# A change to a kernel

A Trainium2 kernel in raw Bass. Each change is traced through the code before it is run; then its result is given, and at the end why.

## The inputs

From the reference program:

~~~python
D_MODEL = 1024
BATCH = 1
SEQ = 256
DEPTH = 1
HEAD_DIM = 64
D_MIX = D_MODEL
MOBA_HEADS = 8
MOBA_BLOCK = 256
MOBA_TOPK = 3
DIFF_HEADS = 4
DIFF_V_DIM = 2 * HEAD_DIM
Q_BLOCK = 128
MOBA_W = MOBA_HEADS * HEAD_DIM
DIFF_QK_W = DIFF_HEADS * 2 * HEAD_DIM
DIFF_V_W = DIFF_HEADS * DIFF_V_DIM
PROJ_COLS = 3 * MOBA_W + 2 * DIFF_QK_W + DIFF_V_W
SPLITS = (MOBA_W, 2 * MOBA_W, 3 * MOBA_W, 3 * MOBA_W + DIFF_QK_W, 3 * MOBA_W + 2 * DIFF_QK_W)
PEER_HEADS = 8
PEER_N_KEYS = 128
PEER_N_EXPERTS = PEER_N_KEYS * PEER_N_KEYS
PEER_D_QUERY = 256
PEER_D_HALF = PEER_D_QUERY // 2
PEER_TOPK = 16
PEER_CHUNK = 128
RMS_EPS = 1e-6
kernel_name = 'hybrid_moba_diffattn_peer_layer'
_drawn_inputs = setup_inputs
def setup_inputs(seed: int = 0) -> dict:
    key = jax.random.key(seed)
    ks = jax.random.split(key, 13)
    f32 = jnp.float32
    def nrm(k, shape, scale):
        return jax.random.normal(k, shape, f32) * scale
    def gain(k, shape):
        return 1.0 + 0.02 * jax.random.normal(k, shape, f32)
    return {
        'x': nrm(ks[0], (BATCH, SEQ, D_MODEL), 1.0),
        'norm1_g': gain(ks[1], (DEPTH, D_MODEL)),
        'w_in': nrm(ks[2], (DEPTH, D_MODEL, PROJ_COLS), D_MODEL ** -0.5),
        'moba_qk_norm_g': gain(ks[3], (DEPTH, 2, HEAD_DIM)),
        'diff_qk_norm_g': gain(ks[4], (DEPTH, 2, HEAD_DIM)),
        'diff_lambda': nrm(ks[5], (DEPTH, 4, HEAD_DIM), 0.1),
        'diff_subln_g': gain(ks[6], (DEPTH, DIFF_V_DIM)),
        'w_out': nrm(ks[7], (DEPTH, D_MIX, D_MODEL), D_MIX ** -0.5),
        'norm2_g': gain(ks[8], (DEPTH, D_MODEL)),
        'peer_w_query': nrm(ks[9], (DEPTH, D_MODEL, PEER_HEADS * PEER_D_QUERY), D_MODEL ** -0.5),
        'peer_sub_keys': nrm(ks[10], (DEPTH, PEER_HEADS, 2, PEER_N_KEYS, PEER_D_HALF), PEER_D_HALF ** -0.5),
        'peer_u': nrm(ks[11], (DEPTH, PEER_N_EXPERTS, D_MODEL), D_MODEL ** -0.5),
        'peer_v': nrm(ks[12], (DEPTH, PEER_N_EXPERTS, D_MODEL), 0.3),
    }
def setup_inputs(seed=0):
    import zlib
    import numpy as np
    out = dict(_drawn_inputs(seed))
    spreads = {}
    factors = {'moba_qk_norm_g': 5.768, 'diff_qk_norm_g': 3.136, 'diff_subln_g': 3.366, 'norm2_g': 3.195}
    for name, (base, spread) in spreads.items():
        noise = np.random.default_rng([zlib.crc32(name.encode()), seed]).standard_normal(out[name].shape)
        drawn = base * np.exp(spread * noise) if base else spread * noise
        out[name] = __import__('jax').numpy.asarray(drawn.astype(out[name].dtype))
    for name, factor in factors.items():
        out[name] = (out[name] * factor).astype(out[name].dtype)
    return out
~~~

## The kernel

This version passes the check below. Parts that the changes do not touch are left out, as marked.

~~~python
import math
from contextlib import ExitStack
import concourse.bass as bass
from concourse import mybir
F32 = mybir.dt.float32
F32R = mybir.dt.float32r
U32 = mybir.dt.uint32
BF16 = mybir.dt.bfloat16
ALU = mybir.AluOpType
ACT = mybir.ActivationFunctionType
AX = mybir.AxisListType
P = 128
SEQ = 256
D = 1024
HALVES = SEQ // P
KD = D // P
HEAD = 64
MOBA_HEADS = 8
DIFF_HEADS = 4
COLS = 512
TOPK = 16
PEER_HEADS = 8
N_KEYS = 128
HP = PEER_HEADS * 2
EPS = 1e-6
LAM_INIT = 0.8 - 0.6 * math.exp(-0.3 * 0)
MASKED = -1.0e30
REMOVED = -3.0e38
W_LOADS = 4
W_PARTS = 3
CHUNK = 4 * COLS
PROJ_CHUNKS = 12
SBUF_END = 229344
CAND_ROWS = 17
BLOCK_ORDER = [3, 4, 0, 1, 5, 2]
QK_TURN = {0: 0, 1: 1, 2: 2, 3: 3}
QK_TENSOR = [2, 3, 0, 1]
INSTANCES = MOBA_HEADS + 2 * DIFF_HEADS
U_RING = 10
V_RING = 9
DIAG_RING = 8
GROUP = 4
LAG = 8
ADDED_ROWS = (245, 247, 249, 251, 253, 254)
UNITS = HALVES * PEER_HEADS
GATHERS = UNITS * TOPK
GROUPS = GATHERS // GROUP
UNIT_GROUPS = TOPK // GROUP
SBUF_X_GROUPS = 3
PROBS = 9
PROBS_BANK = [2, 2, 3, 5, 5, 0, 1, 0, 1]
MIXES_READY = {0: 1, 3: 2, 4: 3}
MIX_AFTER = {0: 0, 4: 1, 6: 4}
D_VALUES = [1, 5]
M_VALUES = [3, 9]
M_EXPS = [4, 12]
SK_BANK = [5, 7, 7, 5]
G1, G2, GQK, GSUB = 0, 8, 16, 20
N_GAINS = 21
def layer(nc, x, norm1_g, w_in, moba_g, diff_g, diff_lambda, subln_g, w_out, norm2_g, w_query, sub_keys,
          peer_u, peer_v, out):
    keep = ExitStack()
    base = (nc.sbuf_base + 31) // 32 * 32
    class Region:
        def __init__(self, at, end=None):
            self.at = at
            self.end = end
        def put(self, name, shape, dt=F32):
            t = nc.alloc_sbuf_tensor_at(name, shape, dt, offset=self.at)
            size = 2 if dt == BF16 else 4
            for n in shape[1:]:
                size *= n
            self.at += (size + 31) // 32 * 32
            assert self.end is None or self.at <= self.end
            return t
    whole = Region(base)
    ident = whole.put("ident", [P, P])
    gains = whole.put("gains", [P, N_GAINS])
    g2_row = whole.put("g2_row", [P, D])
# ... lines 80 to 82 left out
    tiny = {}
# ... lines 84 to 87 left out
        tiny[name] = whole.put("t_" + name, [P, n])
# ... lines 89 to 107 left out
    def block_of(size):
        at = whole.at
        whole.at += size
        assert whole.at <= SBUF_END
        return at
    K = 1024
# ... lines 114 to 138 left out
    squares = Region(sq_at).put("squares", [P, 2, COLS])
    skT = Region(skt_at).put("skT", [P, HP, N_KEYS])
    scaled = Region(scaled_at).put("scaled", [P, HALVES, D])
# ... lines 142 to 153 left out
    featT = [Region(normed_at).put("featT0", [P, KD, P]), Region(xn_at + 4 * K).put("featT1", [P, KD, P])]
# ... lines 155 to 166 left out
    with keep:
        xg = keep.enter_context(nc.psum_tensor("xg", [P, 2, COLS], F32))
        ps = [xg[:, 0, :], xg[:, 1, :]]
        ps += [keep.enter_context(nc.psum_tensor(f"bank{i}", [P, COLS], F32)) for i in range(2, 8)]
        def sem(name):
            return keep.enter_context(nc.semaphore(name))
        x_loaded = [sem(f"x_loaded{h}") for h in range(HALVES)]
        gains_loaded = sem("gains_loaded")
# ... lines 175 to 178 left out
        g2_loaded = sem("g2_loaded")
# ... lines 180 to 189 left out
        ssq_done = sem("ssq_done")
# ... lines 191 to 226 left out
        x2_done = sem("x2_done")
        rstd2_ready = sem("rstd2_ready")
        x2_scaled = sem("x2_scaled")
        featT_done = sem("featT_done")
        featT_ready = [sem("featT_ready_low"), sem("featT_ready_high")]
        xg_ready = sem("xg_ready")
# ... lines 233 to 236 left out
        scores_ready = sem("scores_ready")
# ... lines 238 to 246 left out
        y_ready = [sem(f"y_ready{h}") for h in range(HALVES)]
        def y_bank(h, c):
            return 6 + h - 2 * c
        def query_event(e):
            return divmod(e, HP)
        def multiplied(n):
            return n - sum(r < n for r in ADDED_ROWS)
        def need(eng, s, value):
            if not isinstance(value, int) or value > 0:
                eng.wait_ge(s, value)
        def w_source(j):
            if j >= PROJ_CHUNKS:
                kh, c = divmod(j - PROJ_CHUNKS, 2)
                m, kh = w_out, 1 - kh
            else:
                w, kh = divmod(j, 2)
                m, c = w_in, BLOCK_ORDER[w]
            return m[0, kh * COLS:(kh + 1) * COLS, c * COLS:(c + 1) * COLS].rearrange("(k p) n -> p k n", p=P)
        def instance(n):
            if n < MOBA_HEADS:
                return 0, n // 2, HEAD * (n % 2)
            i, j = divmod(n - MOBA_HEADS, 2)
            return 1, i, HEAD * j
        def batch(b):
            h, at = (0, b) if b < 4 else (1, b - 4)
            wide = 4 // (h + 1)
            pair, r = divmod(at, 2)
            diff = pair < DIFF_HEADS // wide
            first = MOBA_HEADS + 2 * wide * pair + r if diff else 2 * (wide * pair - DIFF_HEADS) + r
            return h, wide, diff, first
        def batch_bank(b):
            return b % 2 + (2 if b < 4 else 0)
        def columns(b):
            h, wide, _, first = batch(b)
            c = h * INSTANCES + first
            return slice(c, c + 2 * wide - 1, 2)
        def soft_cols(b):
            h, wide, _, _ = batch(b)
            return [slice(t * (h + 1) * P, (t + 1) * (h + 1) * P) for t in range(wide)]
        def normalise(eng, q):
            eng.tensor_tensor(normed[:, q % 2, :].rearrange("p (h d) -> p h d", d=HEAD),
                              qk_raw[:, q % 2, :].rearrange("p (h d) -> p h d", d=HEAD),
                              tiny["qk_rs"][:, 8 * q:8 * q + 8].unsqueeze(2).to_broadcast([P, 8, HEAD]), ALU.mult)\
               .then_inc(normed_ready, 1)
        def group_bank(w, h):
            return h + 2 if w == 0 else h
        block = keep.enter_context(nc.Block())
        @block.sync
        def _(sp):
            for h in range(HALVES):
                sp.dma_start(x_sb[:, h, :], x[0, h * P:(h + 1) * P, :]).then_inc(x_loaded[h], 16)
            for j in range(PROJ_CHUNKS + 4):
                if j >= W_LOADS:
                    sp.wait_ge(w_lo_done, j - W_LOADS + 1)
                sp.dma_start(w_raw[:, j % W_LOADS, :].rearrange("p (k n) -> p k n", k=4), w_source(j))\
                  .then_inc(w_loaded[j % W_LOADS], 16)
                if j == 0:
                    rows = [(G1, KD, norm1_g[0].rearrange("(r c) -> r c", c=P)), (G2, KD, norm2_g[0].rearrange("(r c) -> r c", c=P)),
                            (GSUB, 1, subln_g)]
                    for r, n, src in rows:
                        sp.dma_start(gain_rows[r:r + n, :], src).then_inc(gains_loaded, 16)
                    for r, src in ((GQK, moba_g[0]), (GQK + 2, diff_g[0])):
                        for c in range(2):
                            sp.dma_start(gain_rows[r:r + 2, c * HEAD:(c + 1) * HEAD], src).then_inc(gains_loaded, 16)
                    sp.dma_start(lam_in[:, :], diff_lambda.rearrange("a b c -> a (b c)").to_broadcast([P, 4 * HEAD]))\
                      .then_inc(lam_loaded, 16)
                if j == 3:
                    sp.dma_start(g2_row[:, :], norm2_g.to_broadcast([P, D])).then_inc(g2_loaded, 16)
                if j == 5:
                    sp.dma_start(sk_nat[:, :, :], sub_keys[0].rearrange("h a n d -> n (h a) d")).then_inc(sk_loaded, 16)
            def query_weights(i):
                sp.dma_start(wq[i][:, :, :], w_query[0, :, i * 256:(i + 1) * 256].rearrange("(k p) n -> p k n", p=P))\
                  .then_inc(wq_loaded[i], 16)
# ... lines 320 to 324 left out
            query_weights(3)
            sp.wait_ge(x2_done, 4)
            for i in range(4, PEER_HEADS):
                query_weights(i)
            sp.wait_ge(y_ready[0], 2)
            sp.dma_start(out[0, 0:P, :], y_rows[0][:, :]).then_inc(stored, 16)
            for c in range(2):
                sp.wait_ge(y_ready[1], c + 1)
                sp.dma_start(out[0, P:SEQ, c * COLS:(c + 1) * COLS], y_rows[1][:, c * COLS:(c + 1) * COLS]).then_inc(stored, 16)
            sp.wait_ge(stored, 16 * 3)
        @block.gpsimd
        def _(pool):
# ... lines 337 to 344 left out
            for h in range(MOBA_HEADS - 1, -1, -1):
                if h == 0:
                    pool.wait_ge(pool_step, 2 + MOBA_HEADS - 1)
                pool.tensor_scalar(bias_t[:, h, :], dist[:, :], 2.0 ** -(h + 1), None, ALU.mult).then_inc(pool_step, 1)
            pool.wait_ge(pool_step, 2 + MOBA_HEADS)
            pool.affine_select(out=bias_t[:, :, :], in_=bias_t[:, :, :], compare_op=ALU.is_ge, fill=MASKED,
# ... lines 351 to 358 left out
            def gather_u(n):
                u, s = divmod(n, TOPK)
                need(pool, u_used, n - U_RING + 1)
                pool.indirect_dma_start(u_rows[n % U_RING][:, :], None, peer_u[0],
                                        bass.IndirectOffsetOnAxis(ap=expert[:, u, s:s + 1], axis=0))\
                    .then_inc(u_landed[n % U_RING], 16)
            def gather_v(n):
                u, s = divmod(n, TOPK)
                if n - V_RING in ADDED_ROWS:
                    pool.wait_ge(v_added, ADDED_ROWS.index(n - V_RING) + 1)
                else:
                    need(pool, v_used, multiplied(n - V_RING + 1))
                pool.indirect_dma_start(v_rows[n % V_RING][:, :], None, peer_v[0],
                                        bass.IndirectOffsetOnAxis(ap=expert[:, u, s:s + 1], axis=0))\
                    .then_inc(v_landed[n % V_RING], 16)
# ... lines 374 to 391 left out
        def _(act):
            act.wait_ge(ident_ready, 1)
            act.activation(tiny["unused"][:, :], ident[:, 0:2], ACT.Sqrt)
            for h in range(HALVES):
                act.wait_ge(x_loaded[h], 16)
                act.activation(scaled[:, h, :], x_sb[:, h, :], ACT.Square, accum_out=tiny["ssq"][:, h:h + 1])\
                   .then_inc(ssq_done, 1)
            def w_upper(j):
                act.wait_ge(w_loaded[j % W_LOADS], 16 * (j // W_LOADS + 1))
                need(act, w_used, j - W_PARTS + 1)
                act.activation(w_hi[:, j % W_PARTS, :, :].rearrange("p k n -> p (k n)"), w_raw[:, j % W_LOADS, :], ACT.Copy)\
                   .then_inc(w_hi_done, 1)
# ... lines 404 to 406 left out
            act.wait_ge(gainsT_done, 1)
            act.activation(gains[:, :], ps[0][:, 0:N_GAINS], ACT.Copy).then_inc(gains_ready, 1)
            act.wait_ge(gains_ready, 1)
            act.activation(gains[:, GQK:GQK + 3:2], gains[:, GQK:GQK + 3:2], ACT.Copy, scale=HEAD ** -0.5)\
# ... lines 411 to 422 left out
            def group_copy(w, h):
                if h == 0:
                    act.wait_ge(proj_done, w + 1)
                else:
                    act.wait_ge(w_used, 2 * w + 2)
                if w in QK_TURN:
                    need(act, normed_ready, 2 * QK_TURN[w] + h - 1)
                    to = qk_raw[:, h, :]
                else:
                    to = v_sb[:, 5 - w, h, :]
                act.activation(to, ps[group_bank(w, h)][:, :], ACT.Copy).then_inc(copied, 1)
            def qkT_evac(q):
                b, h = QK_TENSOR[q // 2], q % 2
                act.wait_ge(qkT_done, q + 1)
                to = qt[h][:, b // 2, :, :] if b % 2 == 0 else kt[:, b // 2, :, h * P:(h + 1) * P]
                act.activation(to, ps[4 + h][:, :].rearrange("p (b t) -> p b t", b=4), ACT.Copy,
                               scale=gains[:, GQK + b:GQK + b + 1]).then_inc(qkT_ready, 1)
            def skT_evac(j):
                act.wait_ge(skT_done, j + 1)
                act.activation(skT[:, 4 * j:4 * j + 4, :], ps[SK_BANK[j]][:, :].rearrange("p (a n) -> p a n", a=4), ACT.Copy)\
                   .then_inc(skT_ready, 1)
            def exponentials(b):
                h, wide, diff, first = batch(b)
                act.wait_ge(nmax_ready, b + 1)
                for t, cols in enumerate(soft_cols(b)):
                    c = h * INSTANCES + first + 2 * t
                    ins = act.activation(soft[:, b % 4, cols], soft[:, b % 4, cols], ACT.Exp,
                                         bias=tiny["nmax"][:, c:c + 1], accum_out=tiny["sums"][:, c:c + 1])
                ins.then_inc(exp_done, 1)
            def probs_evac(s):
                act.wait_ge(probsT_done, s + 1)
                need(act, values_done, s - 1)
                act.activation(probsT[:, s % 2, :], ps[PROBS_BANK[s]][:, :], ACT.Copy).then_inc(probsT_ready, 1)
            def d_squares(h):
                act.wait_ge(values_done, D_VALUES[h])
                act.activation(scaled[:, h, 0:COLS], ps[7][:, :], ACT.Square).then_inc(d_sq_done, 1)
            def d_deviation(h):
                act.wait_ge(d_ms_ready, h + 1)
                act.activation(tiny["d_sd"][:, 4 * h:4 * h + 4], tiny["d_ms"][:, 4 * h:4 * h + 4], ACT.Sqrt).then_inc(d_sd_ready, 1)
            def mixT_evac(h, kh):
                act.wait_ge(mixT_done, 2 * h + 2 - kh)
                act.activation(mixT[h][:, 4 * kh:4 * kh + 4, :].rearrange("p k t -> p (k t)"), ps[5 + 2 * kh][:, :], ACT.Copy,
                               scale=gains[:, GSUB:GSUB + 1] if kh else 1.0).then_inc(mixT_ready, 1)
            for j in range(PROJ_CHUNKS):
                w = j // 2
# ... lines 468 to 478 left out
                if turn is not None:
                    need(act, qk_ms_ready, turn)
                    act.wait_ge(copied, 2 * w)
                    act.activation(squares[:, :, :].rearrange("p a b -> p (a b)"), qk_raw[:, :, :].rearrange("p a b -> p (a b)"),
                                   ACT.Square).then_inc(sq_done, 1)
                    cols = slice(16 * turn, 16 * turn + 16)
                    act.wait_ge(qk_ms_ready, turn + 1)
                    act.activation(tiny["qk_sd"][:, cols], tiny["qk_ms"][:, cols], ACT.Sqrt).then_inc(qk_sd_ready, 1)
                if j == 5:
                    qkT_evac(2)
# ... lines 489 to 503 left out
            d_deviation(0)
            group_copy(5, 0)
            probs_evac(1)
            probs_evac(2)
            mixT_evac(0, 1)
            mixT_evac(0, 0)
            def x2_squares(h):
                for c in range(2):
                    act.wait_ge(x2_done, 2 * h + c + 1)
                    act.activation(scaled[:, h, c * COLS:(c + 1) * COLS], ps[y_bank(h, c)][:, :], ACT.Square,
                                   accum_out=tiny["ssq2"][:, 2 * h + c:2 * h + c + 1]).then_inc(ssq_done, 1)
            def x2_deviation(h):
                act.wait_ge(ms_ready, h + 2)
                act.activation(tiny["sd2"][:, h:h + 1], tiny["ms2"][:, h:h + 1], ACT.Sqrt).then_inc(sd_ready, 1)
            def x2_scale(h, cs):
                act.wait_ge(rstd2_ready, h + 1)
                for c in cs:
                    act.activation(scaled[:, h, c * COLS:(c + 1) * COLS], ps[y_bank(h, c)][:, :], ACT.Copy,
                                   scale=tiny["rstd2"][:, h:h + 1]).then_inc(x2_scaled, 1)
            def feat_evac(h, quad):
                act.wait_ge(featT_done, 2 * h + quad + 1)
                for k in range(4 * quad, 4 * quad + 4):
                    ins = act.activation(featT[h][:, k, :], ps[2 + quad][:, (k % 4) * P:(k % 4 + 1) * P],
                                         ACT.Copy, scale=gains[:, G2 + k:G2 + k + 1])
                ins.then_inc(featT_ready[0], 1)
            def scores_evac(e):
                h, hp = query_event(e)
                act.wait_ge(scores_done, e + 1)
                i, a = divmod(hp, 2)
                if h == 0:
                    need(act, expert_ready, i - 3)
                to = (scores0[:, i % 4, a, :], scores1[:, i, a, :])[h]
                act.activation(to, ps[2 + e % 2][:, 0:P], ACT.Copy).then_inc(scores_ready, 1)
            def query_evac(e):
                act.wait_ge(query_done, e + 1)
                if e >= 2:
                    act.wait_ge(scores_done, e - 1)
                act.activation(qT[:, e % 2, :], ps[2 + e % 2][:, 0:P], ACT.Copy).then_inc(query_ready, 1)
            x2_squares(0)
            x2_deviation(0)
            x2_scale(0, (1,))
            skT_evac(0)
            feat_evac(0, 0)
            skT_evac(1)
            query_evac(0)
            query_evac(1)
            scores_evac(0)
            scores_evac(1)
            exponentials(4)
            exponentials(5)
            act.wait_ge(late_v_done, 1)
            act.activation(v_sb[:, 0, 1, :], ps[5][:, :], ACT.Copy).then_inc(copied, 1)
            query_evac(2)
            query_evac(3)
            scores_evac(2)
# ... lines 559 to 569 left out
            def gate_exp(u):
                act.wait_ge(gexp_in, u + 1)
                act.activation(gexp[:, u, :], gexp[:, u, :], ACT.Exp).then_inc(gexp_done, 1)
            def gelu(g):
                u, s = divmod(g * GROUP, TOPK)
                act.wait_ge(u_used, (g + 1) * GROUP)
                act.activation(h_gelu[:, u % 4, s:s + GROUP], h_dot[:, u % 4, s:s + GROUP], ACT.Gelu).then_inc(gelu_done, 1)
            def diagonal(n):
                u, s = divmod(n, TOPK)
                m = multiplied(n)
                need(act, v_used, m - DIAG_RING + 1)
                act.activation(diag[:, m % DIAG_RING, :], ident[:, :], ACT.Copy, scale=act_w[:, u % 4, s:s + 1])\
                   .then_inc(diag_ready, 1)
# ... lines 583 to 587 left out
            act.wait_ge(probsT_ready, PROBS)
            act.wait_ge(xg_ready, 1)
            for c in range(2):
                act.activation(xg[:, c, :], scaled[:, 0, c * COLS:(c + 1) * COLS], ACT.Copy).then_inc(xg_in_psum, 1)
            d_squares(1)
            d_deviation(1)
            for g in range(GROUPS + 1):
                if g < GROUPS:
                    gelu(g)
                if g == 11:
                    x2_deviation(1)
                if g == 13:
                    x2_scale(1, (0, 1))
                if g:
                    act.wait_ge(act_ready, g)
                    for n in range((g - 1) * GROUP, g * GROUP):
                        if n not in ADDED_ROWS:
                            diagonal(n)
                        if n == 9:
                            mixT_evac(1, 1)
                            mixT_evac(1, 0)
                        if n == 25:
                            x2_squares(1)
                        if n == 56:
                            feat_evac(1, 0)
                            feat_evac(1, 1)
                        u, at = divmod(n - 2, TOPK)
                        if u == 0:
                            if at == 4:
# ... lines 617 to 647 left out
        def _(dve):
            steps = [0]
            def mark(ins):
                steps[0] += 1
                ins.then_inc(dve_step, 1)
                return steps[0]
            def link(ins):
                dve.wait_ge(dve_step, mark(ins))
            dve.wait_ge(ssq_done, 2)
            dve.tensor_scalar(tiny["ms"][:, :], tiny["ssq"][:, :], 1.0 / D, EPS, ALU.mult, ALU.add).then_inc(ms_ready, 1)
            dve.wait_ge(sd_ready, 1)
            link(dve.reciprocal(tiny["rstd"][:, :], tiny["sd"][:, :]))
# ... lines 660 to 662 left out
            def w_rest(j):
                dve.wait_ge(w_hi_done, j + 1)
                dve.tensor_tensor(w_lo[:, j % W_PARTS, :, :].rearrange("p k n -> p (k n)"), w_raw[:, j % W_LOADS, :],
                                  w_hi[:, j % W_PARTS, :, :].rearrange("p k n -> p (k n)").bitcast(F32), ALU.subtract)\
                   .then_inc(w_lo_done, 1)
# ... lines 668 to 682 left out
            def bias_and_max(b):
                h, wide, diff, first = batch(b)
                dve.wait_ge(logits_done, b + 1)
                logits, to = ps[batch_bank(b)][:, :], soft[:, b % 4, :]
                logits, shaped = (a.rearrange("p (i k) -> p i k", i=wide) for a in (logits, to))
                head = first - MOBA_HEADS - b % 2 + 1 if diff else first
                table = bias_t[:, head:head + 2 * wide - 1:2, P - h * P:SEQ]
                link(dve.tensor_tensor(shaped, logits, table, ALU.add))
                dve.tensor_reduce(tiny["nmax"][:, columns(b)], shaped, AX.X, ALU.max, negate=True).then_inc(nmax_ready, 1)
# ... lines 692 to 710 left out
            def d_mean(h):
                dve.wait_ge(d_sq_done, h + 1)
                link(dve.tensor_reduce(tiny["d_ss"][:, 4 * h:4 * h + 4], scaled[:, h, 0:COLS].rearrange("p (h d) -> p h d", d=P),
                                       AX.X, ALU.add))
                dve.tensor_scalar(tiny["d_ms"][:, 4 * h:4 * h + 4], tiny["d_ss"][:, 4 * h:4 * h + 4], 1.0 / P, EPS,
                                  ALU.mult, ALU.add).then_inc(d_ms_ready, 1)
            def d_scale(h):
                dve.wait_ge(d_sd_ready, h + 1)
                link(dve.reciprocal(tiny["d_rs"][:, 4 * h:4 * h + 4], tiny["d_sd"][:, 4 * h:4 * h + 4]))
                dve.tensor_tensor(scaled[:, h, COLS:D].rearrange("p (h d) -> p h d", d=P),
                                  ps[7][:, :].rearrange("p (h d) -> p h d", d=P),
                                  tiny["d_rs"][:, 4 * h:4 * h + 4].unsqueeze(2).to_broadcast([P, DIFF_HEADS, P]),
                                  ALU.mult).then_inc(mix_ready, 1)
            def moba_scale(h):
                c = h * INSTANCES
                dve.wait_ge(exp_done, M_EXPS[h])
                link(dve.reciprocal(tiny["rsum"][:, c:c + MOBA_HEADS], tiny["sums"][:, c:c + MOBA_HEADS]))
                dve.wait_ge(values_done, M_VALUES[h])
                dve.tensor_tensor(scaled[:, h, 0:COLS].rearrange("p (h d) -> p h d", d=HEAD),
                                  ps[5][:, :].rearrange("p (h d) -> p h d", d=HEAD),
                                  tiny["rsum"][:, c:c + MOBA_HEADS].unsqueeze(2).to_broadcast([P, MOBA_HEADS, HEAD]),
                                  ALU.mult).then_inc(mix_ready, 1)
            for j in range(PROJ_CHUNKS):
                w = j // 2
# ... lines 735 to 769 left out
            def x2_mean(h):
                dve.wait_ge(ssq_done, 2 + 2 * h + 2)
                link(dve.tensor_tensor(tiny["ssq2s"][:, h:h + 1], tiny["ssq2"][:, 2 * h:2 * h + 1],
                                       tiny["ssq2"][:, 2 * h + 1:2 * h + 2], ALU.add))
                dve.tensor_scalar(tiny["ms2"][:, h:h + 1], tiny["ssq2s"][:, h:h + 1], 1.0 / D, EPS, ALU.mult, ALU.add)\
                   .then_inc(ms_ready, 1)
            def x2_rstd(h):
                dve.wait_ge(sd_ready, h + 2)
                dve.reciprocal(tiny["rstd2"][:, h:h + 1], tiny["sd2"][:, h:h + 1]).then_inc(rstd2_ready, 1)
            x2_mean(0)
            x2_rstd(0)
            dve.wait_ge(rstd2_ready, 1)
            dve.tensor_scalar(scaled[:, 0, 0:COLS], ps[y_bank(0, 0)][:, :], tiny["rstd2"][:, 0:1], None, ALU.mult)\
               .then_inc(x2_scaled, 1)
            dve.wait_ge(featT_done, 2)
            for k in range(4, KD):
                ins = dve.tensor_scalar(featT[0][:, k, :], ps[3][:, (k % 4) * P:(k % 4 + 1) * P], gains[:, G2 + k:G2 + k + 1],
                                        None, ALU.mult)
            ins.then_inc(featT_ready[1], 1)
            bias_and_max(4)
            bias_and_max(5)
            dve.wait_ge(g2_loaded, 16)
            dve.tensor_tensor(scaled[:, 0, :], scaled[:, 0, :], g2_row[:, :], ALU.mult).then_inc(xg_ready, 1)
            def top_keys(u):
                h, i = divmod(u, PEER_HEADS)
                r2 = u % 2
                dve.wait_ge(scores_ready, HP * h + 2 * i + 2)
                score = [(scores0[:, i % 4, a, :], scores1[:, i, a, :])[h] for a in range(2)]
                at, last = [0, 0], 0
                for r in range(2):
                    top = slice(8 * r, 8 * r + 8)
                    for a in range(2):
                        if r:
                            dve.wait_ge(dve_step, at[a])
                        at[a] = mark(dve.max(key_val[:, r2, a, top], score[a]))
                    for a in range(2):
                        dve.wait_ge(dve_step, at[a])
                        last = mark(dve.max_index(key_idx[:, r2, a, top], key_val[:, r2, a, top], score[a]))
                        if r == 0:
                            at[a] = mark(dve.match_replace(score[a], key_val[:, r2, a, top], score[a], REMOVED))
                return last
# ... lines 811 to 825 left out
            def experts(u):
# ... lines 827 to 841 left out
                dve.scalar_tensor_tensor(expert[:, u, :], pair_idx[:, 0, :], float(N_KEYS), pair_idx[:, 1, :],
                                         ALU.mult, ALU.add).then_inc(expert_ready, 1)
            keys_at, positions_at = [0] * UNITS, [0] * UNITS
            def route(u, part):
                if part == 0:
                    keys_at[u] = top_keys(u)
                elif part == 1:
                    positions_at[u] = top_candidates(u, keys_at[u])
                else:
                    dve.wait_ge(dve_step, positions_at[u])
                    experts(u)
                    dve.tensor_tensor(gexp[:, u, :], best[:, u % 2, :], best[:, u % 2, 0:1].to_broadcast([P, TOPK]),
                                      ALU.subtract).then_inc(gexp_in, 1)
            def dots(g):
                x_of = scaled[:, 0, :] if g < SBUF_X_GROUPS else xg[:, :, :].rearrange("p c n -> p (c n)")
                for n in range(g * GROUP, (g + 1) * GROUP):
                    u, s = divmod(n, TOPK)
                    row = u_rows[n % U_RING]
                    dve.wait_ge(u_landed[n % U_RING], 16 * (n // U_RING + 1))
                    dve.tensor_tensor_reduce(out=row[:, :], in0=row[:, :], in1=x_of, scale=1.0, scalar=0.0,
                                             op0=ALU.mult, op1=ALU.add, accum_out=h_dot[:, u % 4, s:s + 1])\
                       .then_inc(u_used, 1)
            def weights(g):
                u, s = divmod(g * GROUP, TOPK)
                if g % UNIT_GROUPS == 0:
                    dve.wait_ge(gexp_done, u + 1)
                    link(dve.tensor_reduce(gsum[:, 0, u:u + 1], gexp[:, u, :], AX.X, ALU.add))
                    link(dve.reciprocal(gsum[:, 1, u:u + 1], gsum[:, 0, u:u + 1]))
                    link(dve.tensor_scalar(gate[:, u % 2, :], gexp[:, u, :], gsum[:, 1, u:u + 1], None, ALU.mult))
                dve.wait_ge(gelu_done, g + 1)
                dve.tensor_tensor(act_w[:, u % 4, s:s + GROUP], h_gelu[:, u % 4, s:s + GROUP],
                                  gate[:, u % 2, s:s + GROUP], ALU.mult).then_inc(act_ready, 1)
            dve.wait_ge(iota_ready, 1)
            for part in range(3):
# ... lines 876 to 881 left out
            bias_and_max(9)
            dve.wait_ge(xg_ready, 1)
            for g in range(GROUPS):
                if g == SBUF_X_GROUPS:
                    dve.wait_ge(xg_in_psum, 2)
                if g == GROUPS // 2:
                    dve.wait_ge(x2_scaled, 4)
                    dve.tensor_tensor(xg[:, :, :].rearrange("p c n -> p (c n)"), scaled[:, 1, :], g2_row[:, :], ALU.mult)\
                       .then_inc(xg_ready, 1)
                    dve.wait_ge(xg_ready, 2)
                dots(g)
                if g == 0:
                    route(1, 0)
                    bias_and_max(10)
                    bias_and_max(11)
# ... lines 897 to 902 left out
                    route(1, 2)
                    d_scale(1)
                if g == 2:
                    moba_scale(1)
                if g == 10:
                    x2_mean(1)
                if g == 12:
                    x2_rstd(1)
                u, at = divmod(g - 2, UNIT_GROUPS)
                if 0 < u and at < 3 and u + 2 < UNITS:
                    route(u + 2, at)
                if g == 4:
                    route(2, 0)
# ... lines 916 to 919 left out
            for k, n in enumerate(ADDED_ROWS):
# ... lines 921 to 924 left out
                if k == 0:
                    dve.tensor_scalar(added[:, :], row, weight, None, ALU.mult).then_inc(v_added, 1)
                else:
                    dve.wait_ge(v_added, k)
                    dve.scalar_tensor_tensor(added[:, :], row, weight, added[:, :], ALU.mult, ALU.add).then_inc(v_added, 1)
            dve.wait_ge(v_added, len(ADDED_ROWS))
            dve.wait_ge(v_used, multiplied(GATHERS))
            for c in range(2):
                cols = slice(c * COLS, (c + 1) * COLS)
                dve.tensor_tensor(y_rows[1][:, cols], ps[y_bank(1, c)][:, :], added[:, cols], ALU.add).then_inc(y_ready[1], 1)
        @block.tensor
        def _(pe):
# ... lines 937 to 939 left out
            for pair in range(4):
                for i in range(2):
                    k = 2 * pair + i
                    for h in range(HALVES):
                        ins = pe.transpose(ps[4 + pair][:, i * SEQ + h * P:i * SEQ + (h + 1) * P],
                                           scaled[:, h, k * P:(k + 1) * P], ident[:, :])
                ins.then_inc(xnT_done, 1)
                if pair == 1:
                    pe.wait_ge(gains_loaded, 16 * 7)
                    pe.transpose(ps[0][:, 0:N_GAINS], gain_rows[:, :], ident[0:N_GAINS, 0:N_GAINS]).then_inc(gainsT_done, 1)
            def chunk_products(j, h, bank):
                kh = j % 2
                for k in range(4):
                    for n, (a, b) in enumerate(((xn_hi, w_hi), (xn_hi, w_lo), (xn_lo, w_hi))):
                        ins = mm(ps[bank][:, :], a[:, 4 * kh + k, h * P:(h + 1) * P], b[:, j % W_PARTS, k, :],
                                 start=kh == 0 and k == 0 and n == 0, stop=kh == 1 and k == 3 and n == 2)
                return ins
            def qk_transposes(q):
                pe.wait_ge(normed_ready, q + 1)
                for b in range(4):
                    ins = pe.transpose(ps[4 + q % 2][:, b * P:(b + 1) * P], normed[:, q % 2, b * P:(b + 1) * P], ident[:, :])
                ins.then_inc(qkT_done, 1)
            def key_transposes(j):
                for i in range(4):
                    ins = pe.transpose(ps[SK_BANK[j]][:, i * P:(i + 1) * P], sk_nat[:, 4 * j + i, :], ident[:, :])
                ins.then_inc(skT_done, 1)
            def logits(b):
                h, wide, diff, first = batch(b)
                for t, cols in enumerate(soft_cols(b)):
                    kind, blk, r = instance(first + 2 * t)
                    rows = slice(r, r + HEAD)
                    ins = mm(ps[batch_bank(b)][:, cols], qt[h][rows, kind, blk, :], kt[rows, kind, blk, 0:(h + 1) * P],
                             start=True, stop=True)
                ins.then_inc(logits_done, 1)
            def mixed_transposes(s):
                pe.wait_ge(mixed_ready, MIXES_READY[s])
                for t in range(4):
                    ins = pe.transpose(ps[PROBS_BANK[s]][:, t * P:(t + 1) * P], mixed[:, t * P:(t + 1) * P], ident[:, :])
                ins.then_inc(probsT_done, 1)
            def soft_transposes(s, b):
                pe.wait_ge(exp_done, b + 1)
                for t in range(4):
                    ins = pe.transpose(ps[PROBS_BANK[s]][:, t * P:(t + 1) * P], soft[:, b % 4, t * P:(t + 1) * P], ident[:, :])
                ins.then_inc(probsT_done, 1)
            def values(s, b):
                h, wide, diff, first = batch(b)
                pe.wait_ge(probsT_ready, s + 1)
                kind, bank, width = (1, 7, P) if diff else (0, 5, HEAD)
                for t in range(wide):
                    i = (first - MOBA_HEADS) // 2 + t if diff else first + 2 * t
                    cols = slice(i * width, (i + 1) * width)
                    for kc in range(h + 1):
                        at = (t * (h + 1) + kc) * P
                        ins = mm(ps[bank][:, cols], probsT[:, s % 2, at:at + P], v_sb[:, kind, kc, cols],
                                 start=kc == 0, stop=kc == h)
                ins.then_inc(values_done, 1)
            for j in range(PROJ_CHUNKS):
                w, kh = divmod(j, 2)
                pe.wait_ge(w_hi_done if j < 2 else w_lo_done, j + 1)
                if j < 2:
                    for n in range(3):
                        if n == 1:
                            pe.wait_ge(w_lo_done, j + 1)
                        for k in range(4):
                            if k % 2 == 0 and n != 1:
                                pe.wait_ge((xn_hi_done, None, xn_lo_done)[n], 2 * kh + k // 2 + 1)
                            for h in range(HALVES):
                                a, b = (xn_hi, xn_hi, xn_lo)[n], (w_hi, w_lo, w_hi)[n]
# ... lines 1008 to 1046 left out
            def x_into(h, c):
                mm(ps[y_bank(h, c)][:, :], ident[:, :], x_sb[:, h, c * COLS:(c + 1) * COLS], start=True, stop=False)
            def mix_transposes(h, kh):
                pe.wait_ge(mix_ready, 2 * h + 2 - kh)
                for k in range(4 * kh, 4 * kh + 4):
                    ins = pe.transpose(ps[5 + 2 * kh][:, (k % 4) * P:(k % 4 + 1) * P], scaled[:, h, k * P:(k + 1) * P], ident[:, :])
                ins.then_inc(mixT_done, 1)
            def out_product(h, c, kh, k):
                j = PROJ_CHUNKS + 2 * (1 - kh) + c
                if h == 0 and k == 0:
                    pe.wait_ge(w_loaded[j % W_LOADS], 16 * (j // W_LOADS + 1))
                if k == 0 and c == 0:
                    pe.wait_ge(mixT_ready, 2 * h + 2 - kh)
                last = kh == 0 and k == 3
                ins = mm(ps[y_bank(h, c)][:, :], mixT[h][:, 4 * kh + k, :], w_raw[:, j % W_LOADS, k * COLS:(k + 1) * COLS],
                         start=False, stop=last)
                if last:
                    ins.then_inc(x2_done, 1)
            x_into(0, 0)
            mix_transposes(0, 1)
# ... lines 1067 to 1073 left out
            mix_transposes(0, 0)
            for k in range(4):
                out_product(0, 1, 1, k)
            for c in range(2):
                for k in range(4):
                    out_product(0, c, 0, k)
            def x2_transposes(h):
                pe.wait_ge(x2_scaled, 2 * h + 2)
                for k in range(KD):
                    ins = pe.transpose(ps[2 + k // 4][:, (k % 4) * P:(k % 4 + 1) * P], scaled[:, h, k * P:(k + 1) * P],
                                       ident[:, :])
                    if k % 4 == 3:
                        ins.then_inc(featT_done, 1)
            def key_scores(e):
                h, hp = query_event(e)
                pe.wait_ge(query_ready, e + 1)
                mm(ps[2 + e % 2][:, 0:P], qT[:, e % 2, :], skT[:, hp, :], start=True, stop=True).then_inc(scores_done, 1)
            def query(e):
                h, hp = query_event(e)
                i, c = divmod(hp, 2)
                if c == 0:
                    pe.wait_ge(wq_loaded[i], 16)
                if e >= 2:
                    pe.wait_ge(scores_ready, e - 1)
                for k in range(KD):
                    if e == 0 and k % 4 == 0:
                        pe.wait_ge(featT_ready[k // 4], 1)
                    ins = mm(ps[2 + e % 2][:, 0:P], wq[i][:, k, c * P:(c + 1) * P], featT[h][:, k, :],
                             start=k == 0, stop=k == KD - 1)
                ins.then_inc(query_done, 1)
            def head_queries(i):
                query(2 * i)
                query(2 * i + 1)
                key_scores(2 * i)
                key_scores(2 * i + 1)
            pe.wait_ge(sk_loaded, 16)
            key_transposes(0)
            key_transposes(1)
            logits(4)
            logits(5)
            x2_transposes(0)
            head_queries(0)
            pe.wait_ge(skT_ready, 1)
            chunk_products(PROJ_CHUNKS - 2, 1, 5)
            chunk_products(PROJ_CHUNKS - 1, 1, 5).then_inc(late_v_done, 1)
            pe.wait_ge(nmax_ready, 5)
            logits(6)
            pe.wait_ge(nmax_ready, 6)
            logits(7)
# ... lines 1123 to 1154 left out
            def out_step(step):
                if step == 0:
                    x_into(1, 0)
                elif step < 5:
                    out_product(1, 0, 1, step - 1)
                elif step == 5:
                    pe.wait_ge(mixT_ready, 4)
                    x_into(1, 1)
                elif step < 10:
                    out_product(1, 1, 1, step - 6)
                else:
                    out_product(1, (step - 10) // 4, 0, (step - 10) % 4)
            for n in range(GATHERS):
# ... lines 1168 to 1185 left out
                    out_step(n - 11)
                if 16 <= n <= 22:
                    for step in range(2 * n - 27, min(2 * n - 25, 18)):
                        out_step(step)
                if n == 52:
                    pe.wait_ge(scores_ready, 12)
                    x2_transposes(1)
                if n == 57:
                    pe.wait_ge(featT_ready[0], 3)
                if n == 4:
                    query(4)
                if n == 6:
                    query(5)
                if n == 7:
                    key_scores(4)
# ... lines 1201 to 1218 left out
_INS = ['x', 'norm1_g', 'w_in', 'moba_qk_norm_g', 'diff_qk_norm_g', 'diff_lambda', 'diff_subln_g', 'w_out', 'norm2_g',
        'peer_w_query', 'peer_sub_keys', 'peer_u', 'peer_v']
def kernel(**inputs):
# ... lines 1222 to 1227 left out
    for name in _INS:
        a = _np.ascontiguousarray(inputs[name])
        arrays[f"in_{name}_dram"] = a
        args.append(nc.dram_tensor(f"in_{name}_dram", a.shape, _mybir.dt.from_np(a.dtype), kind="ExternalInput").ap())
    args.append(nc.dram_tensor("out_0_dram", (1, SEQ, D), _mybir.dt.float32, kind="ExternalOutput").ap())
# ... lines 1233 to 1236 left out
~~~

## The check

Each version is built for the chip and then run in the instruction-level simulator with its race detector on. The run must end, and the outputs must be finite and agree with the reference within bounds. A version can fail by a data race, a semaphore race, a deadlock, NaN or inf, wrong values, a read of memory that it has not written, or a refusal by the build. The simulator fills memory that was never written with NaN and refuses most reads of bytes that still belong to an earlier tile.

## Change 1, to the kernel above

~~~diff
--- before.py
+++ after.py
@@ -55,8 +55,8 @@
 M_VALUES = [3, 9]
 M_EXPS = [4, 12]
 SK_BANK = [5, 7, 7, 5]
-G1, G2, GQK, GSUB = 0, 8, 16, 20
-N_GAINS = 21
+G1, GQK, GSUB = 0, 8, 12
+N_GAINS = 13
 def layer(nc, x, norm1_g, w_in, moba_g, diff_g, diff_lambda, subln_g, w_out, norm2_g, w_query, sub_keys,
           peer_u, peer_v, out):
     keep = ExitStack()
@@ -301,8 +301,7 @@
                 sp.dma_start(w_raw[:, j % W_LOADS, :].rearrange("p (k n) -> p k n", k=4), w_source(j))\
                   .then_inc(w_loaded[j % W_LOADS], 16)
                 if j == 0:
-                    rows = [(G1, KD, norm1_g[0].rearrange("(r c) -> r c", c=P)), (G2, KD, norm2_g[0].rearrange("(r c) -> r c", c=P)),
-                            (GSUB, 1, subln_g)]
+                    rows = [(G1, KD, norm1_g[0].rearrange("(r c) -> r c", c=P)), (GSUB, 1, subln_g)]
                     for r, n, src in rows:
                         sp.dma_start(gain_rows[r:r + n, :], src).then_inc(gains_loaded, 16)
                     for r, src in ((GQK, moba_g[0]), (GQK + 2, diff_g[0])):
@@ -507,48 +506,44 @@
             probs_evac(2)
             mixT_evac(0, 1)
             mixT_evac(0, 0)
-            def x2_squares(h):
-                for c in range(2):
-                    act.wait_ge(x2_done, 2 * h + c + 1)
-                    act.activation(scaled[:, h, c * COLS:(c + 1) * COLS], ps[y_bank(h, c)][:, :], ACT.Square,
-                                   accum_out=tiny["ssq2"][:, 2 * h + c:2 * h + c + 1]).then_inc(ssq_done, 1)
+            def x2_squares(h, c):
+                act.wait_ge(x2_done, 2 * h + c + 1)
+                unread = scaled[:, 1, c * COLS:(c + 1) * COLS] if h else squares[:, c, :]
+                act.activation(unread, ps[y_bank(h, c)][:, :], ACT.Square,
+                               accum_out=tiny["ssq2"][:, 2 * h + c:2 * h + c + 1]).then_inc(ssq_done, 1)
             def x2_deviation(h):
                 act.wait_ge(ms_ready, h + 2)
                 act.activation(tiny["sd2"][:, h:h + 1], tiny["ms2"][:, h:h + 1], ACT.Sqrt).then_inc(sd_ready, 1)
-            def x2_scale(h, cs):
-                act.wait_ge(rstd2_ready, h + 1)
-                for c in cs:
-                    act.activation(scaled[:, h, c * COLS:(c + 1) * COLS], ps[y_bank(h, c)][:, :], ACT.Copy,
-                                   scale=tiny["rstd2"][:, h:h + 1]).then_inc(x2_scaled, 1)
             def feat_evac(h, quad):
                 act.wait_ge(featT_done, 2 * h + quad + 1)
-                for k in range(4 * quad, 4 * quad + 4):
-                    ins = act.activation(featT[h][:, k, :], ps[2 + quad][:, (k % 4) * P:(k % 4 + 1) * P],
-                                         ACT.Copy, scale=gains[:, G2 + k:G2 + k + 1])
-                ins.then_inc(featT_ready[0], 1)
+                of = 2 if (h, quad) == (0, 1) else 0
+                act.activation(featT[h][:, 4 * quad + of:4 * quad + 4, :].rearrange("p k t -> p (k t)"),
+                               ps[2 + quad][:, of * P:COLS], ACT.Copy).then_inc(featT_ready[0], 1)
             def scores_evac(e):
                 h, hp = query_event(e)
                 act.wait_ge(scores_done, e + 1)
+                act.wait_ge(rstd2_ready, h + 1)
                 i, a = divmod(hp, 2)
                 if h == 0:
                     need(act, expert_ready, i - 3)
                 to = (scores0[:, i % 4, a, :], scores1[:, i, a, :])[h]
-                act.activation(to, ps[2 + e % 2][:, 0:P], ACT.Copy).then_inc(scores_ready, 1)
+                act.activation(to, ps[2 + e % 2][:, 0:P], ACT.Copy, scale=tiny["rstd2"][:, h:h + 1]).then_inc(scores_ready, 1)
             def query_evac(e):
                 act.wait_ge(query_done, e + 1)
                 if e >= 2:
                     act.wait_ge(scores_done, e - 1)
                 act.activation(qT[:, e % 2, :], ps[2 + e % 2][:, 0:P], ACT.Copy).then_inc(query_ready, 1)
-            x2_squares(0)
+            x2_squares(0, 0)
+            feat_evac(0, 0)
+            feat_evac(0, 1)
+            skT_evac(0)
+            x2_squares(0, 1)
             x2_deviation(0)
-            x2_scale(0, (1,))
-            skT_evac(0)
-            feat_evac(0, 0)
-            skT_evac(1)
             query_evac(0)
             query_evac(1)
             scores_evac(0)
             scores_evac(1)
+            skT_evac(1)
             exponentials(4)
             exponentials(5)
             act.wait_ge(late_v_done, 1)
@@ -596,8 +591,6 @@
                     gelu(g)
                 if g == 11:
                     x2_deviation(1)
-                if g == 13:
-                    x2_scale(1, (0, 1))
                 if g:
                     act.wait_ge(act_ready, g)
                     for n in range((g - 1) * GROUP, g * GROUP):
@@ -607,7 +600,8 @@
                             mixT_evac(1, 1)
                             mixT_evac(1, 0)
                         if n == 25:
-                            x2_squares(1)
+                            x2_squares(1, 0)
+                            x2_squares(1, 1)
                         if n == 56:
                             feat_evac(1, 0)
                             feat_evac(1, 1)
@@ -776,20 +770,21 @@
             def x2_rstd(h):
                 dve.wait_ge(sd_ready, h + 2)
                 dve.reciprocal(tiny["rstd2"][:, h:h + 1], tiny["sd2"][:, h:h + 1]).then_inc(rstd2_ready, 1)
+            def x2_gain(h, c):
+                dve.wait_ge(x2_done, 2 * h + c + 1)
+                cols = slice(c * COLS, (c + 1) * COLS)
+                dve.tensor_tensor(scaled[:, h, cols], ps[y_bank(h, c)][:, :], g2_row[:, cols], ALU.mult).then_inc(x2_scaled, 1)
+            dve.wait_ge(g2_loaded, 16)
+            x2_gain(0, 0)
+            x2_gain(0, 1)
+            dve.wait_ge(featT_done, 2)
+            dve.tensor_copy(featT[0][:, 4:6, :].rearrange("p k t -> p (k t)"), ps[3][:, 0:2 * P]).then_inc(featT_ready[1], 1)
             x2_mean(0)
             x2_rstd(0)
-            dve.wait_ge(rstd2_ready, 1)
-            dve.tensor_scalar(scaled[:, 0, 0:COLS], ps[y_bank(0, 0)][:, :], tiny["rstd2"][:, 0:1], None, ALU.mult)\
-               .then_inc(x2_scaled, 1)
-            dve.wait_ge(featT_done, 2)
-            for k in range(4, KD):
-                ins = dve.tensor_scalar(featT[0][:, k, :], ps[3][:, (k % 4) * P:(k % 4 + 1) * P], gains[:, G2 + k:G2 + k + 1],
-                                        None, ALU.mult)
-            ins.then_inc(featT_ready[1], 1)
             bias_and_max(4)
             bias_and_max(5)
-            dve.wait_ge(g2_loaded, 16)
-            dve.tensor_tensor(scaled[:, 0, :], scaled[:, 0, :], g2_row[:, :], ALU.mult).then_inc(xg_ready, 1)
+            dve.wait_ge(rstd2_ready, 1)
+            dve.tensor_scalar(scaled[:, 0, :], scaled[:, 0, :], tiny["rstd2"][:, 0:1], None, ALU.mult).then_inc(xg_ready, 1)
             def top_keys(u):
                 h, i = divmod(u, PEER_HEADS)
                 r2 = u % 2
@@ -886,8 +881,9 @@
                     dve.wait_ge(xg_in_psum, 2)
                 if g == GROUPS // 2:
                     dve.wait_ge(x2_scaled, 4)
-                    dve.tensor_tensor(xg[:, :, :].rearrange("p c n -> p (c n)"), scaled[:, 1, :], g2_row[:, :], ALU.mult)\
-                       .then_inc(xg_ready, 1)
+                    dve.wait_ge(rstd2_ready, 2)
+                    dve.tensor_scalar(xg[:, :, :].rearrange("p c n -> p (c n)"), scaled[:, 1, :], tiny["rstd2"][:, 1:2], None,
+                                      ALU.mult).then_inc(xg_ready, 1)
                     dve.wait_ge(xg_ready, 2)
                 dots(g)
                 if g == 0:
@@ -906,6 +902,8 @@
                     moba_scale(1)
                 if g == 10:
                     x2_mean(1)
+                    x2_gain(1, 0)
+                    x2_gain(1, 1)
                 if g == 12:
                     x2_rstd(1)
                 u, at = divmod(g - 2, UNIT_GROUPS)
@@ -945,7 +943,7 @@
                                            scaled[:, h, k * P:(k + 1) * P], ident[:, :])
                 ins.then_inc(xnT_done, 1)
                 if pair == 1:
-                    pe.wait_ge(gains_loaded, 16 * 7)
+                    pe.wait_ge(gains_loaded, 16 * 6)
                     pe.transpose(ps[0][:, 0:N_GAINS], gain_rows[:, :], ident[0:N_GAINS, 0:N_GAINS]).then_inc(gainsT_done, 1)
             def chunk_products(j, h, bank):
                 kh = j % 2
@@ -1077,13 +1075,12 @@
             for c in range(2):
                 for k in range(4):
                     out_product(0, c, 0, k)
-            def x2_transposes(h):
-                pe.wait_ge(x2_scaled, 2 * h + 2)
-                for k in range(KD):
-                    ins = pe.transpose(ps[2 + k // 4][:, (k % 4) * P:(k % 4 + 1) * P], scaled[:, h, k * P:(k + 1) * P],
+            def x2_transposes(h, quad):
+                pe.wait_ge(x2_scaled, 2 * h + quad + 1)
+                for k in range(4 * quad, 4 * quad + 4):
+                    ins = pe.transpose(ps[2 + quad][:, (k % 4) * P:(k % 4 + 1) * P], scaled[:, h, k * P:(k + 1) * P],
                                        ident[:, :])
-                    if k % 4 == 3:
-                        ins.then_inc(featT_done, 1)
+                ins.then_inc(featT_done, 1)
             def key_scores(e):
                 h, hp = query_event(e)
                 pe.wait_ge(query_ready, e + 1)
@@ -1096,8 +1093,10 @@
                 if e >= 2:
                     pe.wait_ge(scores_ready, e - 1)
                 for k in range(KD):
-                    if e == 0 and k % 4 == 0:
-                        pe.wait_ge(featT_ready[k // 4], 1)
+                    if e == 0 and k in (0, 6):
+                        pe.wait_ge(featT_ready[0], 1 + k // 6)
+                    if e == 0 and k == 4:
+                        pe.wait_ge(featT_ready[1], 1)
                     ins = mm(ps[2 + e % 2][:, 0:P], wq[i][:, k, c * P:(c + 1) * P], featT[h][:, k, :],
                              start=k == 0, stop=k == KD - 1)
                 ins.then_inc(query_done, 1)
@@ -1106,13 +1105,14 @@
                 query(2 * i + 1)
                 key_scores(2 * i)
                 key_scores(2 * i + 1)
+            x2_transposes(0, 0)
             pe.wait_ge(sk_loaded, 16)
             key_transposes(0)
-            key_transposes(1)
+            x2_transposes(0, 1)
             logits(4)
             logits(5)
-            x2_transposes(0)
             head_queries(0)
+            key_transposes(1)
             pe.wait_ge(skT_ready, 1)
             chunk_products(PROJ_CHUNKS - 2, 1, 5)
             chunk_products(PROJ_CHUNKS - 1, 1, 5).then_inc(late_v_done, 1)
@@ -1189,9 +1189,10 @@
                         out_step(step)
                 if n == 52:
                     pe.wait_ge(scores_ready, 12)
-                    x2_transposes(1)
+                    x2_transposes(1, 0)
+                    x2_transposes(1, 1)
                 if n == 57:
-                    pe.wait_ge(featT_ready[0], 3)
+                    pe.wait_ge(featT_ready[0], 4)
                 if n == 4:
                     query(4)
                 if n == 6:
~~~

### Trace

1. The hunks in order:
 - Gain table: `G2` goes, `GQK, GSUB = 8, 12`, `N_GAINS = 13`, and one DMA fewer on `gains_loaded`.
 - ACT: `x2_squares(h, c)` writes `squares` for h=0. `x2_scale` goes. `feat_evac` is a plain copy, split for (0,1). `scores_evac` scales by `rstd2`. `skT_evac(1)` moves later.
 - ACT main loop: the g==13 call goes, and n==25 calls both halves.
 - DVE: `x2_gain` writes `scaled` from PSUM times `g2_row`. `tensor_copy` fills `featT[0]` blocks 4-5. `rstd2` is applied in place on `scaled[:, 0]`, and into `xg` for half 1.
 - PE: the gain wait becomes 16*6, `x2_transposes` is split by quad, `featT_ready` values change, and `key_transposes(1)` moves behind `head_queries(0)`.

2. Gains. The DMAs are `rows` (2 entries) plus 2 sources times 2 columns, 6 in all, so 96 = `16 * 6`. Rows 0-7 hold norm1, 8-9 moba, 10-11 diff and 12 subln, so all 13 are written before the transpose. `gains[:, GQK:GQK+3:2]` selects columns 8 and 10, the two query gains. `GSUB` gives column 12. The printed uses of `G2` are all removed. Closed.

3. Is the algebra kept? Before, the features were x2·rstd·g2. Now `scaled = x2·g2` feeds the queries without rstd. `key_scores` takes `qT` as stationary, so the output partitions are tokens, and `scale=tiny["rstd2"][:, h:h + 1]` multiplies each token's row. The chain is linear, so the scores agree up to rounding. The expert dots use `scaled[:, 0, :]` after its multiply by rstd, and half 1 uses `xg = scaled[:, 1]·rstd2[:, 1:2]`. Half 1's scores wait for `rstd2_ready` 2, which `x2_rstd(1)` posts at g==12. Values hold.

4. `x2_scaled` and `featT_done`. The increments are `x2_gain(0,0)` 1, `(0,1)` 2, `(1,0)` 3, `(1,1)` 4. `x2_transposes(h, quad)` waits for 1, 2, 3, 4, and each call posts one `featT_done`. DVE posts 3 and 4 at g==10, PE needs them at n==52, and the g==32 wait for 4 agrees. All increments now come from one engine in order.

5. `featT_ready`. For half 0, `featT_ready[0]` reaches 1 with blocks 0-3 and 2 with blocks 6-7; `featT_ready[1]` reaches 1 with blocks 4-5. `query(0)` waits for [0]≥1 at k=0, [1]≥1 at k=4 and [0]≥2 at k=6. Each block is covered. `query(1)` writes bank 3 only after `query(0)` has passed those waits, so both evacuations of bank 3 are over. Half 1 raises [0] to 3 and 4, and n==57 waits for 4. Good.

6. Can the new order deadlock?
 - PE finishes `out_product(0, ...)`, giving `x2_done` 2.
 - DVE posts `x2_scaled` 1, 2.
 - PE does quad 0, keys 0 and quad 1.
 - ACT evacuates quad 0, quad 1 and keys 0, then squares c=1, giving `ssq_done` 4.
 - DVE, past `featT_done` 2, posts `ms_ready` 2; ACT posts `sd_ready` 2; DVE posts `rstd2_ready` 1.
 - ACT serves queries 0 and 1, then scores 0 and 1.
 - PE does `key_transposes(1)` and ACT does `skT_evac(1)`.
 - `exponentials(4)` needs only `nmax_ready` 5 from DVE.
 No cycle appears.

7. Does the in-place `scaled[:, 0, :]` multiply hit PE's reads? DVE has already waited for `featT_done` 2, which the last transpose of half 0 posts, and waits for `rstd2_ready` 1. Its earlier `x2_gain` writes are covered too, since the transposes followed `x2_scaled` 2. For half 1, `x2_mean(1)` waits for `ssq_done` 6 before `x2_gain(1, ...)` overwrites the squares that ACT wrote in `scaled[:, 1]`. Ordered.

8. `squares` as a dump. Its last ACT use, turn 3, is followed by `act.wait_ge(qk_ms_ready, turn + 1)`, so DVE has read it. Its address is in left-out lines; an alias cannot be judged. Gathered rows could not collide, since the experts depend on scores which ACT posts after these squares.

9. Key banks. `SK_BANK` gives bank 5, then 7. Bank 5 was freed by `mixT_ready` 2, which `out_product(0, c, 0, 0)` required. `chunk_products` into bank 5 still follows `skT_ready` 1. Key scores 0 and 1 read `skT` blocks 0 and 1 from `skT_evac(0)`, which stands ahead of `query_evac(0)` on ACT, whose FIFO the Trainium skill's PSUM page calls strict. `skT_evac(1)` stands ahead of `query_evac(2)` and of `exponentials(4)`, so PE work behind either signal is ordered. The next write to bank 7 lies in left-out PE lines; it cannot be followed directly.

10. Do other banks clash by write? Quad 0 and quad 1 write banks 2 and 3, last read by `probs_evac(1)` and `(2)`, which precede `mixT_evac(0, ...)` on ACT; PE passed `mixT_ready`. `y_bank(0, c)` is 6 and 4; expert products into them need diagonals that ACT makes far later. `featT[0]` overlays `normed`, whose PE reads are long past. No unordered write is found.

11. Do ACT and DVE now read one bank at once? `x2_squares(0,0)` and `x2_gain(0,0)` both wait only for `x2_done` 1 and both read bank 6. For c=1, bank 4, DVE usually runs well ahead, since ACT first evacuates quad 1, which needs `x2_scaled` 2. In bank 3, ACT reads columns 256-511 and DVE 0-255, both after `featT_done` 2. So two unordered read pairs exist, banks 6 and 3. The Trainium skill's PSUM page counts ScalarE-read against VectorE-read on one bank and quadrant as a collision on silicon. The check is a simulator with a race detector; reads leave every byte unchanged, and no data order is missing. Whether a bank conflict between two reads is reported there is not settled by the code. This remains the main doubt.

12. Operands. `tensor_tensor` takes one PSUM input and one SBUF input. `tensor_copy` reads PSUM and writes SBUF in fp32. `tensor_scalar` writes `xg` in PSUM in fp32, across banks 0 and 1 as the removed multiply did. ACT's scale is a [P, 1] pointer. All are legal.

13. Weighing. Values, counts and waits agree, and every new write is ordered in the printed lines. The riskiest new access is the paired read of banks 6 and 3 by ACT and DVE; both sides follow PE's completed writes through `x2_done` and `featT_done`, and the next writer of bank 3 waits for both. A pass is the likelier outcome, with a reported bank conflict as the alternative.

Verdict before the run: it passes the check (chance of passing: 69 in 100).

### Result

The version failed with a data race.

~~~text
PsumBankConflict: PSUM bank conflict (core 0): Activation READ(bank6) and the earlier DVE READ(bank6) both use PSUM bank 6, partitions 0-31, and nothing orders them: the earlier instruction is DVE instruction #71 and engine Activation is only synchronized with DVE instructions through #70.
Prior Instruction I-3593 : DVE TensorTensor wait:S[x2_done]>=1 out=[dt.float32@scaled_107_set:[[2048, 128], [1, 512]]] in=[dt.float32@bank6_set:[[512, 128], [1, 512]], dt.float32@g2_row_51_set:[[1024, 128], [1, 512]]] op=AluOpType.mult  update:S[x2_scaled]++1
Current Instruction I-2463 : ACT Activation wait:S[x2_done]>=1 out=[dt.float32@squares_105_set:[[1024, 128], [1, 512]], dt.float32@t_ssq2_74_set:[[4, 128], [1, 1]]] in=[dt.float32@bank6_set:[[512, 128], [1, 512]], 0, 1, 0] func=ActivationFunctionType.Square  update:S[ssq_done]++1
~~~

## Trying a fix

Step 11 found it: DVE #71, `x2_gain(0, 0)`, and Activation's `x2_squares(0, 0)` share only `x2_done` 1 on bank 6. Bank 3 has the same slip after `featT_done` 2. ACT must wait for each DVE read; that direction leaves the transposes independent of ACT's squares.

~~~diff
--- before.py
+++ after.py
@@ -509,4 +509,6 @@
             def x2_squares(h, c):
                 act.wait_ge(x2_done, 2 * h + c + 1)
+                if h == 0:
+                    act.wait_ge(x2_scaled, c + 1)
                 unread = scaled[:, 1, c * COLS:(c + 1) * COLS] if h else squares[:, c, :]
                 act.activation(unread, ps[y_bank(h, c)][:, :], ACT.Square,
@@ -518,4 +520,6 @@
                 act.wait_ge(featT_done, 2 * h + quad + 1)
                 of = 2 if (h, quad) == (0, 1) else 0
+                if of:
+                    act.wait_ge(featT_ready[1], 1)
                 act.activation(featT[h][:, 4 * quad + of:4 * quad + 4, :].rearrange("p k t -> p (k t)"),
                                ps[2 + quad][:, of * P:COLS], ACT.Copy).then_inc(featT_ready[0], 1)
~~~

ACT now reads banks 6 and 4 after `x2_scaled` 1 and 2, and bank 3 after `featT_ready[1]` 1. DVE posts all three before `x2_mean(0)` waits on ACT, so no cycle arises. Half 1 is already ordered by `ssq_done` 6 and gets no wait. What remains is an alias of `squares`, or a left-out PE line that relied on the earlier place of `skT_evac(1)`. A pass is likelier. Chance of passing: 75 in 100.

The patched version passed the check.

The run confirms that the patch ends the reported conflict on bank 6, though it was not made on a chip. It tested both hunks together, and no report named bank 3, so the need for the bank 3 wait rests on reading the code. The patch cures the fault and keeps the whole change. It gives up the overlap of ACT's and DVE's reads in banks 6 and 3. For bank 4 the new wait adds nothing, since `feat_evac(0, 1)` already follows `x2_scaled` 2.

## Why change 1 failed

The deciding rule comes from the run's report and from the Trainium skill's PSUM page: two engines on one bank and quadrant need an order between them, reads included. Before the change, DVE's read of `ps[y_bank(0, 0)]` waited for `rstd2_ready` 1, which depends on ACT's squares, and DVE alone read bank 3 for blocks 4 to 7 of half 0.

A chip would be at risk too: that page measured ScalarE read with VectorE read on one bank and quadrant raising `PSUM_COLLISION`, with wrong data in colliding reads.

The trace in hindsight. Step 11 found the pairs, quoted the chip rule, and then set it aside: "reads leave every byte unchanged, and no data order is missing". That leaned on a race detector that looks only for changed data, which the step itself called not settled by the code. Since the rule it quoted counts two reads as a collision, the unordered pairs should have decided the verdict.

Step 11 also left c=1 at "usually". It is ordered: ACT passes `feat_evac(0, 1)`, hence `featT_done` 2, which needs `x2_scaled` 2, posted by DVE's bank 4 read. Step 10's "No unordered write is found" asked only about writes. Step 13 relied on both readers following PE's writes, which gives no order between the readers, and ranked a certain unordered pair below a pass.

To carry over. When a change lets two engines access the same quadrant of one PSUM bank, reads included, look for a wait or a chain of waits that orders one access before the other. A TensorE signal that both wait for gives no such order.
